# A change to a kernel

A Trainium2 kernel in raw Bass. Each change is traced through the code before it is run; then its result is given, and at the end why.

## The inputs

From the reference program:

~~~python
D_MODEL = 1024
BATCH = 1
SEQ = 512
DEPTH = 1
D_MIX = D_MODEL
HEAD_DIM = 64
RWKV_WIDTH = D_MIX // 2
SB_WIDTH = D_MIX - RWKV_WIDTH
RWKV_HEADS = RWKV_WIDTH // HEAD_DIM
SB_HEADS = SB_WIDTH // HEAD_DIM
DECAY_LORA = 64
ICLR_LORA = 64
SHIFT_COLS = 3 * RWKV_WIDTH + DECAY_LORA + ICLR_LORA
RWKV_COLS = SHIFT_COLS + RWKV_WIDTH
SB_COLS = 4 * SB_WIDTH
IN_COLS = RWKV_COLS + SB_COLS
Q_BLOCK = 128
NORM_EPS = 1e-6
GN_EPS = 64e-5
N_MIXERS = 4
CHUNK = 64
CONV_K = 5
PLE_DIM = 256
GDN_QK_HEADS = 8
GDN_V_HEADS = 16
GDN_HEAD_DIM = 128
GDN_KEY_WIDTH = GDN_QK_HEADS * GDN_HEAD_DIM
GDN_VAL_WIDTH = GDN_V_HEADS * GDN_HEAD_DIM
GDN_CONV_CH = 2 * GDN_KEY_WIDTH + GDN_VAL_WIDTH
GDN_IN = GDN_CONV_CH + GDN_VAL_WIDTH + 4 * GDN_V_HEADS
M2_D_INNER = 2 * D_MODEL
M2_HEAD_DIM = 64
M2_HEADS = M2_D_INNER // M2_HEAD_DIM
M2_GROUPS = 4
M2_HEADS_PER_GROUP = M2_HEADS // M2_GROUPS
M2_STATE = 128
M2_CONV_CH = M2_D_INNER + 2 * M2_GROUPS * M2_STATE
HG_EXPAND = 128
GLA_HEADS = 4
def setup_inputs(seed=0):
    out = dict(first_inputs(seed))
    for name, value in second_inputs(seed + 1).items():
        if name != "x":
            out[name + "_2"] = value
    return out
def setup_inputs(seed=0):
    import zlib
    import numpy as np
    out = dict(_drawn_inputs(seed))
    spreads = {}
    factors = {'decay_w2': 3.48,
     'k_k': 6.434,
     'k_a': 4.229,
     'rwkv_ln_w': 4.797,
     'rwkv_ln_b': 7.968,
     'sb_norm_g': 4.571,
     'gdn_norm_w_2': 5.218,
     'moe_b_group_2': 140.477,
     'moe_b_router_2': 18.805}
    for name, (base, spread) in spreads.items():
        noise = np.random.default_rng([zlib.crc32(name.encode()), seed]).standard_normal(out[name].shape)
        drawn = base * np.exp(spread * noise) if base else spread * noise
        out[name] = jnp.asarray(drawn.astype(out[name].dtype))
    for name, factor in factors.items():
        out[name] = (out[name] * factor).astype(out[name].dtype)
    return out
~~~

## The kernel

This version passes the check below. Parts that the changes do not touch are left out, as marked.

~~~python
from contextlib import ExitStack
import math
import numpy as np
import concourse.bass as bass
from concourse import mybir
F32 = mybir.dt.float32
BF16 = mybir.dt.bfloat16
U8 = mybir.dt.uint8
U32 = mybir.dt.uint32
I32 = mybir.dt.int32
ALU = mybir.AluOpType
ACT = mybir.ActivationFunctionType
X_AXIS = mybir.AxisListType.X
P = 128
SEQ, D = 512, 1024
NT = SEQ // P
ND = D // P
# ... lines 18 to 29 left out
NEXP, NGRP, EPG, HID = 32, 4, 8, 256
PLE = 256
# ... lines 32 to 40 left out
    def step(self, name=None):
        self.k += 1
        if name is not None:
            self.names[name] = self.k
        n, self.owed = 1 + self.owed, 0
        return self.sem, self.unit * n
# ... lines 47 to 57 left out
    def at(self, name, i=None):
        if "steps" in self.names or "per iteration" in self.names:
            return self.sem, self.value(self.names[name], i)
        return self.sem, self.value(self.names.get(name, 1), i)
    def last(self):
        return self.sem, self.value(self.k, self.i)
    def end(self, i=None):
        if i is None:
            return self.sem, self.unit * self.names.get("steps", 1)
        return self.sem, (i + 2) * (self.unit * (self.per or 1))
# ... lines 68 to 75 left out
def bcast(ap, n):
    return ap.unsqueeze(2).to_broadcast([ap.shape[0], ap.shape[1], n])
def repeat(ap, n):
    return ap.unsqueeze(1).to_broadcast([ap.shape[0], n, ap.shape[1]])
def build(nc, a, out, book):
# ... lines 81 to 91 left out
    ident = sb("ident", [P, P])
    ones = sb("ones", [P, P])
# ... lines 94 to 96 left out
    LT = sb("LT", [P, P])
# ... lines 98 to 106 left out
    arena = sb("arena", [P, 20480])
    mask_by, mask_of = sb("mask_by", [P, P], BF16), sb("mask_of", [P, P], BF16)
    ps = ctx.enter_context(nc.psum_tensor("ps", [P, 8, 512], F32))
    FIXED, FSLOTS = 4, P // 2
    FIXED_GROUPS = ((0, 32, 0), (32, 32, 0), (64, 32, 1), (96, 32, 1))
    GROUPS = ((0, 32, 0), (32, 32, 0), (64, 32, 0), (96, 32, 1))
    BIG = (NEXP - FIXED) // 2
    SMALL = NEXP - BIG
    MAXT = max((2 * SEQ + BIG * 95) // 96, (2 * SEQ * SMALL // NEXP + SMALL * 31) // 32)
    MAXIT = (MAXT + 1) // 2
    NTAB = 2 * MAXIT + 2
# ... lines 118 to 120 left out
    cut = [0]
    def take(*shape):
        n = math.prod(shape)
        ap = arena[:, cut[0]:cut[0] + n]
        cut[0] += n
        assert cut[0] <= arena.shape[1], cut[0]
        if len(shape) == 2:
            return ap.rearrange("p (a b) -> p a b", a=shape[0])
        if len(shape) == 3:
            return ap.rearrange("p (a b c) -> p a b c", a=shape[0], b=shape[1])
        if len(shape) == 4:
            return ap.rearrange("p (a b c d) -> p a b c d", a=shape[0], b=shape[1], c=shape[2])
        return ap
# ... lines 134 to 149 left out
    cut[0] = 7172
# ... lines 151 to 155 left out
    gate = sb("gate", [P, D])
# ... lines 157 to 173 left out
        for q, (c0, n) in enumerate(PIECES):
# ... lines 175 to 180 left out
        for name, at, n in PARAMS:
# ... lines 182 to 207 left out
        def link(ins, name=None):
            ins.then_inc(*su_pool.step(name))
            pool.wait_ge(*su_pool.last())
# ... lines 211 to 283 left out
        def link(ins, name=None):
            ins.then_inc(*su_dve.step(name))
            dve.wait_ge(*su_dve.last())
# ... lines 287 to 315 left out
        link(dve.scalar_tensor_tensor(out=gs, in0=modc[:, 8:16], scalar=1.0, in1=par[:, PAR_G:PAR_G + 8],
                                      op0=ALU.add, op1=ALU.mult), "scales")
# ... lines 318 to 325 left out
    cut[0] = 0
# ... lines 327 to 356 left out
    HALF = (slice(0, HD), slice(HD, P))
    QUARTER = [slice(r * QB, r * QB + QB) for r in range(4)]
    WID = [SEQ - j * P for j in range(NT)]
    OFF = (0, 512, 1024, 896)
# ... lines 361 to 408 left out
        for j, c0 in enumerate(wq_cols):
# ... lines 410 to 693 left out
        def link(ins, name=None):
            ins.then_inc(*S.step(name))
            act.wait_ge(*S.last())
        after(act, SETUP[:2])
        S = lo_act
# ... lines 699 to 714 left out
        S = rw_act
# ... lines 716 to 723 left out
            def weights(h):
                act.wait_ge(*rw_pe.at(f"sb R {h}", n))
                act.activation(wt[:, h, :], ZP[h], ACT.Exp).then_inc(*rw_act.step(f"sb weights {h}"))
# ... lines 727 to 817 left out
        def link(ins, name=None):
            ins.then_inc(*S.step(name))
            pool.wait_ge(*S.last())
        after(pool, SETUP)
        S = lo_pool
# ... lines 823 to 834 left out
        S = rw_pool
# ... lines 836 to 854 left out
        def link(ins, name=None):
            ins.then_inc(*S.step(name))
            dve.wait_ge(*S.last())
# ... lines 858 to 860 left out
        S = lo_dve
# ... lines 862 to 864 left out
        link(dve.scalar_tensor_tensor(out=lora, in0=lora, scalar=mu, in1=loraraw[:, 1:SEQ + 1], op0=ALU.mult, op1=ALU.add))
# ... lines 866 to 876 left out
        S = rw_dve
# ... lines 878 to 1000 left out
    cut[0] = 0
# ... lines 1002 to 1064 left out
        def link(ins, name=None):
            ins.then_inc(*o1_dve.step(name))
            dve.wait_ge(*o1_dve.last())
# ... lines 1068 to 1088 left out
    cut[0] = 0
# ... lines 1090 to 1130 left out
    gate_rows = nc.dram_tensor("gate_rows", (HD, SEQ), F32, kind="Internal").ap()
# ... lines 1132 to 1137 left out
    last = Stage(steps("last_head_products"), steps("last_head_vector"), steps("last_head_scalar"),
                 ago=Stage(loop.pe, loop.dve, loop.act, LOOPS - 1))
# ... lines 1140 to 1147 left out
    def across(m):
        for e in range(2):
            to, of = QUARTER[2 * e:2 * e + 2][::1 if m % 4 < 2 else -1]
# ... lines 1151 to 1156 left out
    def _(sp):
        sp.wait_ge(*o1_pe.at("y 3 1"))
        qkv_cols = ((0, 0, P), (P, D, P), (2 * P, 2 * D, 2 * P))
        for dst, c0, each in qkv_cols:
# ... lines 1161 to 1169 left out
        for d in range(2):
            rows = gate_rows.flatten().rearrange("(a n) -> a n", a=1)[:, 48 * d * SEQ:(48 * d + 2) * SEQ]
            sp.dma_start(XD[:, 2 * d:2 * d + 2, :].rearrange("p b t -> p (b t)"), rows.to_broadcast([P, 2 * SEQ])).then_inc(gr_in.sem, 16)
        sp.wait_ge(*first.pe.at("projected"))
        for dst, c0, each in qkv_cols:
# ... lines 1175 to 1177 left out
        def gate_sums_in(n):
            for d in range(2):
                at = slice((48 * d + 2 * n) * SEQ, (48 * d + 2 * n + 2) * SEQ) if isinstance(n, int) else bass.ds(n * 2 * SEQ + 48 * SEQ * d, 2 * SEQ)
                rows = gate_rows.flatten().rearrange("(a n) -> a n", a=1)[:, at]
# ... lines 1182 to 1200 left out
    def _(pe):
# ... lines 1202 to 1329 left out
        def levels(s, scan):
            for lv in range(1, LEVELS):
                top, joined = lv == LEVELS - 1, lv == LEVELS - 2
                for st in range(3):
                    if st < 2:
# ... lines 1335 to 1340 left out
                        if top:
                            for m in (0, 2, 1, 3, 4, 6, 5, 7):
                                to, of = HALF if m % 4 < 2 else HALF[::-1]
# ... lines 1344 to 1476 left out
        def link(ins, S, name=None):
            ins.then_inc(*S.step(name))
            act.wait_ge(*S.last())
        after(act, OUT1)
        S = ab_act
# ... lines 1482 to 1689 left out
    def _(dve):
        def link(ins, S, name=None):
            ins.then_inc(*S.step(name))
            dve.wait_ge(*S.last())
        after(dve, OUT1)
        S = ab_dve
# ... lines 1696 to 1713 left out
        def gate_sums():
            dve.wait_ge(*ab_pe.at("sums"))
            sums = ps[:, 1, 0:256].rearrange("p (t c) -> p t c", t=NT)
            link(dve.tensor_copy(pre[:, 3, :, :], sums[:, :, 0:32]), S)
            link(dve.tensor_copy(pre[:, 6, :, :], sums[:, :, 32:64]), S)
            link(dve.tensor_tensor(pre[:, 5, :, :], pre[:, 6, :, :], pre[:, 3, :, :], ALU.subtract), S, "sums")
# ... lines 1720 to 1725 left out
        def taps_of(s):
            if s.ago:
                dve.wait_ge(*s.dve.last())
            src = tapsof.rearrange("p n w j -> p n (w j)")[:, next_head(s, 1), :].rearrange("p a c -> p (a c)")
            link(dve.tensor_scalar(taps.rearrange("p w j -> p (w j)"), src, 1.0, None, ALU.mult), s.dve, "taps")
        def columns(s):
            two = next_head(s, 2)
            src = pre[:, 0:3, :, :].rearrange("p q t (d h) -> p (q t d) h", d=2)[:, :, two]
            link(dve.tensor_scalar(pcg[:, 0:3, :, :].rearrange("p q t (d e) -> p (q t d) e", d=2), src, 1.0, None, ALU.mult), s.dve, "columns")
        def scan_columns(s, scan):
            if scan:
                dve.wait_ge(*s.act.at(f"qS {NT - 1}", s.i))
            src = pre[:, 3:7, :, :].rearrange("p q t (d h) -> p (q t d) h", d=2)[:, :, next_head(s, 2)]
            dve.tensor_scalar(pcg[:, 3:7, :, :].rearrange("p q t (d e) -> p (q t d) e", d=2), src, 1.0, None, ALU.mult)\
               .then_inc(*s.dve.step("scan columns"))
        def convolve(s, j):
            raw = ps[:, 6 + PLACE[j] % 2, :]
            dve.wait_ge(*s.act.at(f"centre {j}", s.i))
            for w in (1, 3, 0, 4):
                off = w - TAPS // 2
                to = slice(max(0, -off), SEQ - max(0, off))
                of = slice(max(0, off), SEQ - max(0, -off))
# ... lines 1748 to 1980 left out
    cut[0] = 0
    sets = [take(6 * ND * HID), W[:].rearrange("p h n -> p (h n)")]
    lng, lnb = take(2, D), take(2, D)
# ... lines 1984 to 1987 left out
    rb = take(NGRP + NEXP)
    lg = take(NT, NGRP + NEXP)
    desc = take(EPG)
    ohg, gex, geq = take(NT, NGRP), take(NT, NGRP), take(NT, NGRP)
    prod = take(NT * NGRP, EPG)
    e8, e8b, eq8, oh1, oh2 = [take(NT, EPG) for _ in range(5)]
# ... lines 1994 to 2020 stand in the diff
    wpp = hTall[:, 0:2 * D].rearrange("p (k n) -> p k n", k=2)
    pT = hTall[:, 2 * D:3 * D].rearrange("p (k t) -> p k t", k=2)
    idxu = sb("idxu", [P, NTAB], U32)
    idxf = sb("idxf", [P, 2], U32)
    etab = sb("etab", [1, 2 * NTAB], I32)
    nit = sb("nit", [1, 1], I32)
# ... lines 2027 to 2029 left out
    yd = nc.dram_tensor("expert_rows", (2 * SEQ, D), F32, kind="Internal").ap()
    ring = [sets[1][:, 4096 * s:4096 * s + 4096].rearrange("p (k n) -> p k n", k=4) for s in range(3)]
    w_out2 = a["gdn_w_out_2"][0].rearrange("(k p) n -> p k n", p=P)
    o2_pe, o2_dve, o2_act, o2_pool = steps("out2_products"), steps("out2_vector"), steps("out2_scalar"), steps("out2_pool")
    o2_in = [sem(f"out2_weights_in{s}") for s in range(3)]
    ln_in, rt_in, x2_out, p_in = sem("layernorm_in"), sem("router_in"), sem("x2_rows_out"), sem("p_in")
    KW = ND * HID
    KINDS = ("gate", "up", "down")
    fixed_in = [[sem(f"fixed_{n}_in{b}") for b in range(2)] for n in KINDS]
# ... lines 2039 to 2046 stand in the diff
        t, h = bank // 2, bank % 2
        for k in range(lo, hi):
            pe.matmul(ps[:, bank, :], yT[:, k, t * P:(t + 1) * P], ring[0][:, k, 512 * h:512 * h + 512], start=(k == 0), stop=False)
    def layernorm(dve, act_steps, S, t, which, name, eps, halves):
        def link(ins, n=None):
            ins.then_inc(*S.step(n))
            dve.wait_ge(*S.last())
# ... lines 2054 to 2059 left out
        link(dve.scalar_tensor_tensor(out=xtok[:, t, :], in0=xtok[:, t, :], scalar=mv[:, t, 0:1], in1=lng[:, which, :],
                                      op0=ALU.subtract, op1=ALU.mult))
        dve.wait_ge(*act_steps.at(f"{name} rstd {t}"))
        link(dve.scalar_tensor_tensor(out=xtok[:, t, :], in0=xtok[:, t, :], scalar=lrs[:, t:t + 1], in1=lnb[:, which, :],
                                      op0=ALU.mult, op1=ALU.add), f"{name} {t}")
# ... lines 2065 to 2067 left out
        act.wait_ge(*S.last())
        act.activation(lrs[:, t:t + 1], lrs[:, t:t + 1], ACT.Exp, scale=-0.5).then_inc(*S.step(f"{name} rstd {t}"))
    @runs("sync")
# ... lines 2071 to 2077 stand in the diff
                sp.dma_start(x2d[k * SEQ + t * P:k * SEQ + (t + 1) * P, :], xtok[:, t, :]).then_inc(x2_out, 16)
        sp.wait_ge(*loop.pe.at("projected", LOOPS - 1))
        for c in range(4):
# ... lines 2081 to 2085 left out
            if c == 3:
                sp.wait_ge(*o2_pe.at("y 0"))
            sp.dma_start(ring[c % 3], w_out2[:, 4 * c:4 * c + 4, :]).then_inc(o2_in[c % 3], 16)
        for w in range(2):
            for dst, name in ((lng, "ln_g_2"), (lnb, "ln_b_2")):
                sp.dma_start(dst[:, w, :], flat(name)[:, w * D:(w + 1) * D].to_broadcast([P, D])).then_inc(ln_in, 16)
        for dst, name, c0, n in ((wr, "moe_w_group_2", 0, NGRP), (wr, "moe_w_router_2", NGRP, NEXP)):
# ... lines 2093 to 2100 stand in the diff
        sp.wait_ge(*o2_pe.at("y 2"))
        fixed_load(1, 2)
        for t in range(NT - 1):
            keep_rows(t)
        sp.wait_ge(*o2_pe.at(f"h {NT - 1}"))
# ... lines 2106 to 2112 stand in the diff
            pe.wait_ge(*o2_dve.at(f"x2 {t}"))
            for k in range(ND):
                mm = pe.transpose(ps[:, 2 * t + k // 4, P * (k % 4):P * (k % 4) + P], xtok[:, t, k * P:(k + 1) * P], ident[:])
            mm.then_inc(*o2_pe.step(f"x^T {t}"))
        def logits(t):
            pe.wait_ge(*o2_act.at(f"hT {t}"))
            for k in range(ND):
                mm = pe.matmul(ps[:, 0, NL * t:NL * t + NL], hT[:, k, t * P:(t + 1) * P], wr[:, k, :], start=(k == 0), stop=(k == ND - 1))
            return mm
        NL = NGRP + NEXP
        after(pe, GDN)
        for c in range(4):
            pe.wait_ge(o2_in[c % 3], 16 * (c // 3 + 1))
            for t in range(NT):
                if c == 3 and t == NT - 1:
                    turn_x2(0)
                for h in range(2):
# ... lines 2130 to 2135 left out
                    if c == 3:
                        mm.then_inc(*o2_pe.step(f"h {t}" if h else f"half {t}"))
            if c < 3:
                mm.then_inc(*o2_pe.step(f"y {c}"))
# ... lines 2140 to 2163 stand in the diff
            act.wait_ge(*o2_pe.at(f"x^T {t}"))
            act.activation(hT[:, :, t * P:(t + 1) * P], ps[:, 2 * t:2 * t + 2, :].rearrange("p b (k c) -> p (b k) c", k=4), ACT.Copy)\
               .then_inc(*o2_act.step(f"hT {t}"))
        after(act, GDN)
        rsqrt_of(act, o2_dve, o2_act, 0, "x2")
        rsqrt_of(act, o2_dve, o2_act, 1, "x2")
        keep_xT(0)
        rsqrt_of(act, o2_dve, o2_act, 2, "x2")
        keep_xT(1)
# ... lines 2173 to 2180 stand in the diff
        act.activation(dd, dd, ACT.Exp).then_inc(*o2_act.step("exp experts"))
        o2_act.close()
    @runs("gpsimd")
    def _(pool):
        after(pool, GDN)
        for j in range(EPG):
# ... lines 2187 to 2193 stand in the diff
        pool.wait_ge(*o2_pe.at(f"h {NT - 1}"))
        pool.memset(xg, 0.0).then_inc(*o2_pool.step("token rows zeroed"))
        o2_pool.close()
    ex = {e: steps(f"experts_{n}") for e, n in (("pe", "products"), ("dve", "vector"), ("act", "scalar"), ("pool", "pool"))}
    ex0 = {e: steps(f"fixed_tiles_{n}") for e, n in (("pe", "products"), ("dve", "vector"), ("act", "scalar"), ("pool", "pool"))}
    ex_w = [[steps(f"experts_{n}_in{b}", 16) for b in range(2)] for n in KINDS]
    ex_g = [sem(f"experts_tokens_in{b}") for b in range(2)]
    ex_y = [sem(f"experts_rows_out{b}") for b in range(2)]
# ... lines 2202 to 2205 left out
    def clamp(dve, b, i):
        S = of_tile("dve", i)
        dve.wait_ge(*of_tile("pe", i).at(f"gate {b}", i))
# ... lines 2209 to 2212 left out
        S = of_tile("dve", i)
# ... lines 2214 to 2219 left out
        S = of_tile("dve", i)
# ... lines 2221 to 2226 left out
    def _(dve):
        def link(ins, name=None):
            ins.then_inc(*o2_dve.step(name))
            dve.wait_ge(*o2_dve.last())
        def first_max(onehot, x, m, eq, n):
            link(dve.tensor_reduce(m, x, X_AXIS, ALU.max))
            link(dve.tensor_tensor(eq, x, bcast(m, n), ALU.is_equal))
            link(dve.tensor_tensor(eq, eq, repeat(desc[:, 0:n], NT), ALU.mult))
            link(dve.tensor_reduce(wa, eq, X_AXIS, ALU.max))
            link(dve.tensor_tensor(onehot, eq, bcast(wa, n), ALU.is_equal))
        after(dve, GDN)
        dve.wait_ge(ln_in, 64)
        for t in range(NT):
            def add_mixed(h):
                hs = slice(512 * h, 512 * h + 512)
                dve.wait_ge(*o2_pe.at(f"h {t}" if h else f"half {t}"))
                link(dve.scalar_tensor_tensor(out=xtok[:, t, hs], in0=xtok[:, t, hs], scalar=ALPHA, in1=ps[:, 2 * t + h, :],
                                              op0=ALU.mult, op1=ALU.add))
            layernorm(dve, o2_act, o2_dve, t, 0, "x2", LN_EPS, add_mixed)
        dve.wait_ge(*o2_pe.at("logits"))
        dve.wait_ge(rt_in, 64)
# ... lines 2248 to 2314 stand in the diff
        link(dve.tensor_tensor(picked, pick8, repeat(code, 2 * NT), ALU.mult))
        link(dve.tensor_reduce(st_, picked, X_AXIS, ALU.add))
        link(dve.tensor_scalar(ia, st_, 1024.0, None, ALU.is_ge))
# ... lines 2318 to 2326 stand in the diff
        link(dve.tensor_tensor(qk_, qk_, fac8, ALU.mult))
        link(dve.tensor_tensor(pk_, rd, qk_, ALU.subtract))
        link(dve.tensor_scalar(ia, ia, -96.0, 96.0, ALU.mult, ALU.add))
        link(dve.tensor_tensor(pk_, pk_, ia, ALU.add))
        link(dve.tensor_tensor(Ak, repeat(iota, 2 * NT), bcast(pk_, P), ALU.is_equal))
        link(dve.tensor_tensor(Bk, repeat(iota[:, 0:NTAB], 2 * NT), bcast(st_, NTAB), ALU.is_equal))
        link(dve.tensor_tensor(Bk, Bk, bcast(tok8, NTAB), ALU.mult), "rows")
# ... lines 2334 to 2336 left out
        dve.wait_ge(*ex0["pe"].at("indices"))
        link(dve.tensor_scalar(idxu[:], ps[:, 7, 0:NTAB], float(NOROW), None, ALU.add), "tokens")
        dve.wait_ge(*o2_act.at("exp groups"))
        link(dve.tensor_reduce(gsum4, gex, X_AXIS, ALU.add))
        dve.wait_ge(*o2_act.at("exp experts"))
# ... lines 2342 to 2351 left out
        n_it = iterations(dve)
        S = ex["dve"]
# ... lines 2354 to 2360 left out
    def iterations(eng):
        eng.wait_ge(*o2_dve.at("tables"))
# ... lines 2363 to 2366 left out
    def _(sp):
# ... lines 2368 to 2370 left out
        n_it = iterations(sp)
        for s in loads:
            s.credit(sp)
        with sp.Fori(0, n_it) as i:
            for s in loads:
                s.begin(i)
# ... lines 2377 to 2383 stand in the diff
            for s in loads:
# ... lines 2385 to 2402 stand in the diff
        S = ex0["pool"]
        pool.wait_ge(*o2_dve.at("fixed tokens"))
        pool.wait_ge(x2_out, 32 * NT)
        gather(0, idxf[:, 0:1], S, (fixed_g[0], 16))
        gather(1, idxf[:, 1:2], S, (fixed_g[1], 16))
        pool.wait_ge(*o2_dve.at("tokens"))
        pool.wait_ge(fixed_g[0], 16)
        pool.wait_ge(*ex0["pe"].at("first xg^T"))
        gather(0, idxu[:, 0:1], S, (ex_g[0], 16))
        pool.wait_ge(fixed_g[1], 16)
# ... lines 2413 to 2420 stand in the diff
        S.credit(pool)
        with pool.Fori(0, n_it) as i:
            S.begin(i)
            for b in range(2):
                pool.wait_ge(*ex["pe"].at(f"xg^T {b}", i if b else i - 1))
# ... lines 2426 to 2434 stand in the diff
        def turn(b):
# ... lines 2436 to 2445 stand in the diff
            for f in range(2):
                mm = pe.transpose(ps[:, 4, f * P:(f + 1) * P], gh[:, b, :].rearrange("p (c f) -> p f c", f=2)[:, f, :], ident[:])
            return mm
        def down(b, groups):
# ... lines 2450 to 2456 left out
        S = ex0["pe"]
        pe.wait_ge(fixed_g[0], 16)
        turn(0).then_inc(*S.step("first xg^T"))
        for b in range(2):
            o = 1 - b
# ... lines 2462 to 2468 stand in the diff
                    mm = pe.matmul(ps[:, 7, 0:NTAB], Ak[:, j, :], Bk[:, j, :], start=(j == 0), stop=(j == 2 * NT - 1))
                mm.then_inc(*S.step("indices"))
                pe.wait_ge(fixed_g[1], 16)
# ... lines 2472 to 2474 left out
            pe.wait_ge(*ex0["dve"].at(f"hidden {b}"))
            turn_hidden(b).then_inc(*S.step(f"h^T {b}"))
            pe.wait_ge(*ex0["act"].at(f"h^T {b}"))
            pe.wait_ge(fixed_in[2][b], 32)
            if b:
                pe.wait_ge(*ex0["dve"].at("y 0"))
            down(b, FIXED_GROUPS).then_inc(*S.step(f"down {b}"))
        S.close()
        o2_pe.close()
        n_it = iterations(pe)
        S = ex["pe"]
# ... lines 2486 to 2505 left out
    def _(act):
# ... lines 2507 to 2526 left out
        n_it = iterations(act)
        S = ex["act"]
# ... lines 2529 to 2533 left out
    yg = yTall.rearrange("p (t k d) -> p t k d", t=NT, k=2)
    co_in = [[sem(f"combine_in{t}_{k}") for k in range(2)] for t in range(NT)]
# ... lines 2536 to 2539 left out
    fin_pe, fin_dve, fin_act = steps("last_products"), steps("last_vector"), steps("last_scalar")
    co_pool = steps("combine_pool")
# ... lines 2542 to 2544 left out
    def _(pool):
        n_it = iterations(pool)
        for e in ("pe", "dve", "act"):
            pool.wait_ge(*ex[e].end(n_it - 1))
        for b in range(2):
            pool.wait_ge(ex_g[b], 16 * n_it + 16)
            pool.wait_ge(ex_y[b], 16 * n_it + 16)
        pool.tensor_tensor(spare2[:, 2:3], ones[:, 0:1], ones[:, 0:1], ALU.mult).then_inc(*co_pool.step("rows out"))
        co_pool.close()
# ... lines 2554 to 2565 stand in the diff
        sp.wait_ge(stores, 16 * len(PARTS))
# ... lines 2567 to 2575 stand in the diff
                for k in range(2):
                    mm = pe.matmul(ps[:, 2 * t + h, :], pT[:, k, t * P:(t + 1) * P], wpp[:, k, 512 * h:512 * h + 512], start=(k == 0),
                                   stop=(k == 1))
            mm.then_inc(*fin_pe.step(f"proj {t}"))
        def turn_x(t):
            pe.wait_ge(*fin_dve.at(f"x3 {t}"))
            pe.wait_ge(*fin_act.at(f"xT {t - 1}" if t else f"proj {NT - 1}"))
            for k in range(ND):
                mm = pe.transpose(ps[:, 6 + k // 4, P * (k % 4):P * (k % 4) + P], xtok[:, t, k * P:(k + 1) * P], ident[:])
            mm.then_inc(*fin_pe.step(f"x^T {t}"))
        turn_x(0)
        pe.wait_ge(fin_in, 16)
        for t in range(NT):
# ... lines 2589 to 2592 left out
            for h in range(2):
# ... lines 2594 to 2596 left out
                mm.then_inc(*fin_pe.step(f"gate {t}" if h else f"half {t}"))
                if h == 0 and t < NT - 1:
                    turn_x(t + 1)
        fin_pe.close()
    @runs("scalar")
    def _(act):
        def link(ins, name=None):
            ins.then_inc(*fin_act.step(name))
# ... lines 2605 to 2614 stand in the diff
               .then_inc(*fin_act.step(f"xT {t}"))
        def sigmoid_x(t, c0, n):
            act.wait_ge(*fin_dve.at(f"clamped {t} {c0}"))
# ... lines 2618 to 2626 left out
        for t, c0, n in PARTS:
# ... lines 2628 to 2632 left out
    def _(dve):
        def link(ins, name=None):
            ins.then_inc(*fin_dve.step(name))
            dve.wait_ge(*fin_dve.last())
# ... lines 2637 to 2648 left out
        n_it = iterations(dve)
# ... lines 2650 to 2684 left out
def compose(nc, names, shapes, dtypes):
    args = {n: nc.dram_tensor(f"in_{n}_dram", s, d, kind="ExternalInput").ap() for n, s, d in zip(names, shapes, dtypes)}
    return args, nc.dram_tensor("out_0_dram", (1, SEQ, D), F32, kind="ExternalOutput").ap()
# ... lines 2688 to 2707 left out
~~~

## The check

Each version is built for the chip and then run in the instruction-level simulator with its race detector on. The run must end, and the outputs must be finite and agree with the reference within bounds. A version can fail by a data race, a semaphore race, a deadlock, NaN or inf, wrong values, a read of memory that it has not written, or a refusal by the build. The simulator fills memory that was never written with NaN and refuses most reads of bytes that still belong to an earlier tile.

## Change 1, to the kernel above

~~~diff
--- before.py
+++ after.py
@@ -1994,27 +1994,25 @@
     gmax, gsum4, v1, v2, dd, wa, wb = [take(NT) for _ in range(7)]
     pick = take(2, NT, NEXP)
     both = take(NT, NEXP)
-    sums = take(NT + 1, NEXP)
     cnt, starts, held_by, key, pos, big, code = [take(NEXP) for _ in range(7)]
     iota = take(P)
     tok8 = take(2 * NT)
     rk, rd, lim, st_, qk_, pk_, ia, fac8, r3, neg = [take(2 * NT) for _ in range(10)]
-    etf = take(2 * NTAB)
-    tmp1 = take(MAXIT)
+    nf = take(1)
     cm, tiles2, ends2, starts2 = [take(2, NEXP) for _ in range(4)]
     picked = take(2 * NT, NEXP)
     rows_b = take(2 * NT, FIXED)
-    shared_at = cut[0]
+    pkf, rkf = take(2 * NT, FIXED), take(2 * NT)
+    cmpd, keyc = take(NEXP), take(1)
+    cmpt, etf, pidx = take(2, NEXP), take(2), take(1)
     gh = take(2, HID)
     hgT = take(2, 2, P)
-    ptok = arena[:, shared_at:shared_at + NT * PLE].rearrange("p (t c) -> p t c", t=NT)
+    ptok = lng[:, 0, :].rearrange("p (t c) -> p t c", t=NT)
     yTall = yT[:].rearrange("p k t -> p (k t)")
     hTall = hT[:].rearrange("p k t -> p (k t)")
     xg = yTall[:, 0:2 * D].rearrange("p (b d) -> p b d", b=2)
     xgT = yTall[:, 2 * D:4 * D].rearrange("p (b k t) -> p b k t", b=2, k=ND)
     yrow = yTall[:, 4 * D:6 * D].rearrange("p (b d) -> p b d", b=2)
-    cmp32 = yTall[:, 4 * D:4 * D + NEXP * NEXP].rearrange("p (a b) -> p a b", a=NEXP)
-    cmpt = yTall[:, 4 * D:4 * D + 2 * NTAB * NEXP].rearrange("p (a b) -> p a b", b=NEXP)
     Ak = yTall[:, 6 * D:7 * D].rearrange("p (j r) -> p j r", j=2 * NT)
     Bk = yTall[:, 7 * D:7 * D + 2 * NT * NTAB].rearrange("p (j n) -> p j n", j=2 * NT)
     rows_a = yTall[:, 7 * D + 512:8 * D].rearrange("p (j r) -> p j r", j=2 * NT)
@@ -2039,8 +2037,10 @@
     fin_p_in = sem("last_projection_in")
     def piece(b, j, lane):
         return sets[b][:, KW * (2 * j + lane):KW * (2 * j + lane) + KW]
-    def weights(b, j, lane):
-        return piece(b, j, lane).rearrange("p (k n) -> p k n", k=(ND, ND, 2)[j])
+    def fixed_piece(b, j, lane):
+        return hTall[:, KW * lane:KW * lane + KW] if (b, j) == (0, 0) else piece(b, j, lane)
+    def weights(b, j, lane, of=piece):
+        return of(b, j, lane).rearrange("p (k n) -> p k n", k=(ND, ND, 2)[j])
     def expert_rows(name, e):
         return a[name][0].rearrange("g e (p k) n -> (g e) p (k n)", p=P)[bass.ds(e, 1)].rearrange("a p n -> p (a n)")
     def first_part(pe, bank, lo, hi):
@@ -2071,7 +2071,7 @@
     def _(sp):
         def fixed_load(b, j):
             for lane in range(2):
-                sp.dma_start(piece(b, j, lane), expert_rows(f"moe_w_{KINDS[j]}_2", 2 * b + lane)).then_inc(fixed_in[j][b], 16)
+                sp.dma_start(fixed_piece(b, j, lane), expert_rows(f"moe_w_{KINDS[j]}_2", 2 * b + lane)).then_inc(fixed_in[j][b], 16)
         def keep_rows(t):
             sp.wait_ge(*o2_dve.at(f"x2 {t}"))
             for k in range(2):
@@ -2093,8 +2093,7 @@
             sp.dma_start(dst[:, :, c0:c0 + n], a[name][0].rearrange("(k p) n -> p k n", p=P)).then_inc(rt_in, 16)
         for name, c0, n in (("moe_b_group_2", 0, NGRP), ("moe_b_router_2", NGRP, NEXP)):
             sp.dma_start(rb[:, c0:c0 + n], flat(name).to_broadcast([P, n])).then_inc(rt_in, 16)
-        sp.dma_start(ptok, a["p_2"][0, 0].rearrange("(t p) c -> p t c", p=P)).then_inc(p_in, 16)
-        for j in range(3):
+        for j in range(1, 3):
             fixed_load(0, j)
         sp.wait_ge(*o2_pe.at("y 1"))
         fixed_load(1, 1)
@@ -2106,7 +2105,8 @@
         fixed_load(1, 0)
         keep_rows(NT - 1)
         sp.wait_ge(*o2_pe.at("logits"))
-        sp.dma_start(wpp, a["pe_w_proj_2"][0].rearrange("(k p) n -> p k n", p=P)).then_inc(fin_p_in, 16)
+        fixed_load(0, 0)
+        sp.dma_start(ptok, a["p_2"][0, 0].rearrange("(t p) c -> p t c", p=P)).then_inc(p_in, 16)
     @runs("tensor")
     def _(pe):
         def turn_x2(t):
@@ -2140,24 +2140,28 @@
         turn_x2(1)
         turn_x2(2)
         pe.wait_ge(rt_in, 64)
-        for t in range(NT - 1):
-            logits(t)
+        logits(0)
+        logits(1)
         turn_x2(NT - 1)
+        logits(2)
         logits(NT - 1).then_inc(*o2_pe.step("logits"))
-        pe.wait_ge(p_in, 16)
+        pe.wait_ge(*o2_dve.at("picks"))
+        for t in range(NT):
+            pe.matmul(ps[:, 7, (t + 1) * NEXP:(NT + 1) * NEXP].rearrange("p (n e) -> p n e", e=NEXP), ones[:], repeat(both[:, t, :], NT - t),
+                      start=(t == 0), stop=False, skip_group_check=True)
+        pe.matmul(ps[:, 7, 0:NT * NEXP], LT[:], both.rearrange("p t e -> p (t e)"), start=False, stop=True, skip_group_check=True)\
+          .then_inc(*o2_pe.step("ranks"))
         for k in range(2):
-            for t in range(NT):
-                mm = pe.transpose(ps[:, 4 + k, t * P:(t + 1) * P], ptok[:, t, k * P:(k + 1) * P], ident[:])
-        mm.then_inc(*o2_pe.step("p^T"))
-        pe.wait_ge(*o2_dve.at("picks"))
-        pe.matmul(ps[:, 7, 0:NT * NEXP], LT[:], both.rearrange("p t e -> p (t e)"), start=True, stop=False)
-        pe.wait_ge(*o2_dve.at("sums"))
-        pe.matmul(ps[:, 7, 0:NT * NEXP], ones[:], sums[:, 0:NT, :].rearrange("p t e -> p (t e)"), start=False, stop=True)
-        pe.matmul(ps[:, 7, NT * NEXP:(NT + 1) * NEXP], ones[:], sums[:, NT, :], start=True, stop=True).then_inc(*o2_pe.step("ranks"))
-        pe.wait_ge(*o2_dve.at("fixed rows"))
-        for j in range(2 * NT):
-            mm = pe.matmul(ps[0:FSLOTS, 6, 0:FIXED], rows_a[:, j, :], rows_b[:, j, :], start=(j == 0), stop=(j == 2 * NT - 1))
+            pe.wait_ge(*o2_dve.at(f"fixed rows {k}"))
+            for j in range(NT * k, NT * k + NT):
+                mm = pe.matmul(ps[0:FSLOTS, 6, 0:FIXED], rows_a[:, j, :], rows_b[:, j, :], start=(j == 0), stop=(j == 2 * NT - 1))
         mm.then_inc(*o2_pe.step("fixed indices"))
+        pe.wait_ge(*o2_dve.at("compared"))
+        pe.matmul(ps[:, 5, 0:NEXP], ones[0:NEXP, :], cmpd[0:NEXP, :], start=True, stop=True).then_inc(*o2_pe.step("order"))
+        pe.wait_ge(*o2_dve.at("table ends"))
+        for lane in range(2):
+            mm = pe.matmul(ps[0:1, 4, NTAB * lane:NTAB * lane + NTAB], etf[:, lane:lane + 1], ident[:, 0:NTAB], start=True, stop=True)
+        mm.then_inc(*o2_pe.step("table"))
     @runs("scalar")
     def _(act):
         def keep_xT(t):
@@ -2173,8 +2177,6 @@
         keep_xT(2)
         rsqrt_of(act, o2_dve, o2_act, 3, "x2")
         keep_xT(3)
-        act.wait_ge(*o2_pe.at("p^T"))
-        act.activation(pT, ps[:, 4:6, :], ACT.Copy).then_inc(*o2_act.step("p^T"))
         act.wait_ge(*o2_dve.at("shifted groups"))
         act.activation(gex, gex, ACT.Exp).then_inc(*o2_act.step("exp groups"))
         act.wait_ge(*o2_dve.at("v2 - v1"))
@@ -2187,7 +2189,7 @@
             pool.memset(desc[:, j:j + 1], float(EPG - j)).then_inc(*o2_pool.step())
         pool.iota(iota, [[1, P]], base=0, channel_multiplier=0, allow_small_or_imprecise_dtypes=True).then_inc(*o2_pool.step())
         pool.iota(tok8, [[P, 2 * NT]], base=-NOROW, channel_multiplier=1, allow_small_or_imprecise_dtypes=True).then_inc(*o2_pool.step())
-        pool.memset(sums[:, 0, :], 0.0).then_inc(*o2_pool.step())
+        pool.iota(pidx, [[0, 1]], base=0, channel_multiplier=1, allow_small_or_imprecise_dtypes=True).then_inc(*o2_pool.step())
         pool.memset(held_by, 0.0).then_inc(*o2_pool.step())
         pool.wait_ge(*o2_pool.last())
         pool.memset(held_by[:, 0:FIXED], float(FSLOTS)).then_inc(*o2_pool.step("constants"))
@@ -2248,67 +2250,81 @@
         dve.wait_ge(*o2_pool.at("constants"))
         link(dve.tensor_tensor(lg, ps[:, 0, 0:NT * (NGRP + NEXP)].rearrange("p (t c) -> p t c", t=NT), repeat(rb, NT), ALU.add))
         gl, el = lg[:, :, 0:NGRP], lg[:, :, NGRP:NGRP + NEXP]
-        first_max(ohg, gl, gmax, geq, NGRP)
-        link(dve.tensor_tensor(gex, gl, bcast(gmax, NGRP), ALU.subtract), "shifted groups")
-        for t in range(NT):
-            dve.tensor_tensor(prod[:, NGRP * t:NGRP * t + NGRP, :], el[:, t, :].rearrange("p (g j) -> p g j", g=NGRP),
-                              bcast(ohg[:, t, :], EPG), ALU.mult).then_inc(*o2_dve.step())
-        dve.wait_ge(*o2_dve.last())
+        def by_group(ap):
+            return ap.rearrange("p t (g j) -> p t g j", g=NGRP)
+        def over_experts(ap):
+            return ap.unsqueeze(3).to_broadcast([P, NT, NGRP, EPG])
+        def over_groups(ap):
+            return ap.unsqueeze(2).to_broadcast([P, NT, NGRP, EPG])
+        ROUND = 1.5 * 2.0 ** 23
+        def nearest(out, x):
+            link(dve.tensor_scalar(out, x, ROUND, ROUND, ALU.add, ALU.subtract))
+        link(dve.tensor_reduce(gmax, gl, X_AXIS, ALU.max))
+        link(dve.tensor_tensor(gex, gl, bcast(gmax, NGRP), ALU.subtract))
+        link(dve.scalar_tensor_tensor(out=geq, in0=gex, scalar=0.0, in1=repeat(desc[:, 0:NGRP], NT), op0=ALU.is_equal, op1=ALU.mult),
+             "shifted groups")
+        link(dve.tensor_reduce(wa, geq, X_AXIS, ALU.max))
+        link(dve.tensor_tensor(ohg, geq, bcast(wa, NGRP), ALU.is_equal))
+        link(dve.tensor_tensor(prod.rearrange("p (t g) j -> p t g j", t=NT), by_group(el), over_experts(ohg), ALU.mult))
         link(dve.tensor_reduce(e8, prod.rearrange("p (t g) j -> p t j g", t=NT), X_AXIS, ALU.add))
         first_max(oh1, e8, v1, eq8, EPG)
         link(dve.scalar_tensor_tensor(out=e8b, in0=oh1, scalar=-1e30, in1=e8, op0=ALU.mult, op1=ALU.add))
         first_max(oh2, e8b, v2, eq8, EPG)
+        link(dve.tensor_tensor(e8b, oh1, oh2, ALU.add))
+        link(dve.tensor_tensor(by_group(both), over_experts(ohg), over_groups(e8b), ALU.mult), "picks")
         for k, oh in ((0, oh1), (1, oh2)):
-            for t in range(NT):
-                dve.tensor_tensor(pick[:, k, t, :].rearrange("p (g j) -> p g j", g=NGRP), bcast(ohg[:, t, :], EPG),
-                                  repeat(oh[:, t, :], NGRP), ALU.mult).then_inc(*o2_dve.step())
+            dve.tensor_tensor(by_group(pick[:, k, :, :]), over_experts(ohg), over_groups(oh), ALU.mult).then_inc(*o2_dve.step())
         dve.wait_ge(*o2_dve.last())
-        link(dve.tensor_tensor(both, pick[:, 0, :, :], pick[:, 1, :, :], ALU.add), "picks")
-        for t in range(NT):
-            link(dve.tensor_tensor(sums[:, t + 1, :], sums[:, t, :], both[:, t, :], ALU.add), "sums")
         pick8 = pick.rearrange("p k t e -> p (k t) e")
         link(dve.tensor_tensor(rows_b, pick8[:, :, 0:FIXED], bcast(tok8, FIXED), ALU.mult))
         link(dve.tensor_tensor(dd, v2, v1, ALU.subtract), "v2 - v1")
+        ranks = ps[:, 7, 0:NT * NEXP].rearrange("p (t e) -> p t e", t=NT)
         dve.wait_ge(*o2_pe.at("ranks"))
         for k in range(2):
-            dve.tensor_tensor(picked[:, NT * k:NT * k + NT, :], pick[:, k, :, :],
-                              ps[:, 7, 0:NT * NEXP].rearrange("p (t e) -> p t e", t=NT), ALU.mult).then_inc(*o2_dve.step())
+            dve.tensor_tensor(pkf[:, NT * k:NT * k + NT, :], pick[:, k, :, 0:FIXED], ranks[:, :, 0:FIXED], ALU.mult).then_inc(*o2_dve.step())
         dve.wait_ge(*o2_dve.last())
-        link(dve.tensor_reduce(rk, picked, X_AXIS, ALU.add))
-        link(dve.tensor_tensor(rows_a, repeat(iota[:, 0:FSLOTS], 2 * NT), bcast(rk, FSLOTS), ALU.is_equal), "fixed rows")
+        link(dve.tensor_reduce(rkf, pkf, X_AXIS, ALU.add))
+        for k in range(2):
+            js = slice(NT * k, NT * k + NT)
+            dve.tensor_tensor(rows_a[:, js, :], repeat(iota[:, 0:FSLOTS], NT), bcast(rkf[:, js], FSLOTS), ALU.is_equal)\
+               .then_inc(*o2_dve.step(f"fixed rows {k}"))
         link(dve.tensor_tensor(cnt, ps[:, 7, NT * NEXP:(NT + 1) * NEXP], held_by, ALU.subtract))
         link(dve.tensor_scalar(cnt, cnt, 0.0, None, ALU.max))
         link(dve.scalar_tensor_tensor(out=key, in0=cnt, scalar=float(NEXP), in1=iota[:, 0:NEXP], op0=ALU.mult, op1=ALU.subtract))
-        link(dve.tensor_tensor(cmp32, repeat(key, NEXP), bcast(key, NEXP), ALU.is_gt))
+        link(dve.tensor_tensor(cmpd[0:NEXP, :], key[0:NEXP, :], ident[0:NEXP, 0:NEXP], ALU.mult))
+        link(dve.tensor_reduce(keyc[0:NEXP, :], cmpd[0:NEXP, :], X_AXIS, ALU.add))
+        link(dve.tensor_scalar(cmpd[0:NEXP, :], key[0:NEXP, :], keyc[0:NEXP, 0:1], None, ALU.is_lt), "compared")
         dve.wait_ge(*o2_pe.at("fixed indices"))
         for lane in range(2):
             dve.tensor_scalar(idxf[FSLOTS * lane:FSLOTS * lane + FSLOTS, :], ps[0:FSLOTS, 6, lane:FIXED:2], float(NOROW), None, ALU.add)\
                .then_inc(*o2_dve.step("fixed tokens"))
-        link(dve.tensor_reduce(pos, cmp32, X_AXIS, ALU.add))
-        link(dve.tensor_scalar(big, pos, float(BIG), None, ALU.is_lt))
-        link(dve.tensor_tensor(cm[:, 0, :], big, cnt, ALU.mult))
+        place = ps[:, 5, 0:NEXP]
+        dve.wait_ge(*o2_pe.at("order"))
+        link(dve.scalar_tensor_tensor(out=cm[:, 0, :], in0=place, scalar=float(BIG), in1=cnt, op0=ALU.is_lt, op1=ALU.mult))
         link(dve.tensor_tensor(cm[:, 1, :], cnt, cm[:, 0, :], ALU.subtract))
-        link(dve.tensor_scalar(cm[:, 1, :], cm[:, 1, :], 3.0, None, ALU.mult))
-        link(dve.tensor_scalar(tiles2, cm, 0.0, None, ALU.is_gt))
-        for j in range(1, 6):
-            link(dve.scalar_tensor_tensor(out=tiles2, in0=cm, scalar=float(96 * j), in1=tiles2, op0=ALU.is_gt, op1=ALU.add))
+        for L, m in ((0, 96), (1, 32)):
+            dve.tensor_scalar(tiles2[:, L, :], cm[:, L, :], (m - 1) / 2, 1.0 / m, ALU.add, ALU.mult).then_inc(*o2_dve.step())
+        dve.wait_ge(*o2_dve.last())
+        nearest(tiles2, tiles2)
         for L in range(2):
-            link(dve.tensor_tensor_scan(ends2[:, L, :], ones[:, 0:NEXP], tiles2[:, L, :], 0.0, ALU.mult, ALU.add))
-        link(dve.tensor_tensor(etf[0:1, 0:1], ends2[0:1, 0, NEXP - 1:NEXP], ends2[0:1, 1, NEXP - 1:NEXP], ALU.max))
-        link(dve.tensor_scalar(tmp1[0:1, 0:MAXIT], iota[0:1, 0:MAXIT], 2.0, etf[0:1, 0:1], ALU.mult, ALU.is_lt))
-        link(dve.tensor_reduce(etf[0:1, 0:1], tmp1[0:1, 0:MAXIT], X_AXIS, ALU.add))
-        link(dve.tensor_copy(nit[:], etf[0:1, 0:1]))
-        for L in range(2):
-            dve.tensor_tensor(cmpt[0:1, L * NTAB:(L + 1) * NTAB, :], bcast(iota[0:1, 0:NTAB], NEXP), repeat(ends2[0:1, L, :], NTAB), ALU.is_ge)\
-               .then_inc(*o2_dve.step())
+            dve.tensor_tensor_scan(ends2[:, L, :], ones[:, 0:NEXP], tiles2[:, L, :], 0.0, ALU.mult, ALU.add).then_inc(*o2_dve.step())
         dve.wait_ge(*o2_dve.last())
-        link(dve.tensor_reduce(etf[0:1, :], cmpt[0:1, :, :], X_AXIS, ALU.add))
-        link(dve.tensor_scalar(etab[:], etf[0:1, :], float(NEXP - 1), None, ALU.min), "tables")
+        link(dve.tensor_scalar(cmpt, ends2, pidx[:, 0:1], None, ALU.is_le))
+        link(dve.tensor_reduce(etf, cmpt, X_AXIS, ALU.add), "table ends")
+        link(dve.tensor_tensor(nf[0:1, :], ends2[0:1, 0, NEXP - 1:NEXP], ends2[0:1, 1, NEXP - 1:NEXP], ALU.max))
+        link(dve.tensor_scalar(nf[0:1, :], nf[0:1, :], 0.5, 0.25, ALU.mult, ALU.add))
+        nearest(nit[:], nf[0:1, :])
+        dve.wait_ge(*o2_pe.at("table"))
+        link(dve.tensor_scalar(etab[:], ps[0:1, 4, 0:2 * NTAB], float(NEXP - 1), None, ALU.min), "tables")
+        link(dve.tensor_scalar(big, place, float(BIG), None, ALU.is_lt))
         link(dve.tensor_tensor(starts2, ends2, tiles2, ALU.subtract))
-        link(dve.tensor_tensor(starts, starts2[:, 0, :], starts2[:, 1, :], ALU.subtract))
+        link(dve.scalar_tensor_tensor(out=starts, in0=starts2[:, 0, :], scalar=1024.0, in1=starts2[:, 1, :], op0=ALU.add, op1=ALU.subtract))
         link(dve.tensor_tensor(starts, starts, big, ALU.mult))
-        link(dve.tensor_tensor(starts, starts, starts2[:, 1, :], ALU.add))
-        link(dve.scalar_tensor_tensor(out=code, in0=big, scalar=1024.0, in1=starts, op0=ALU.mult, op1=ALU.add))
+        link(dve.tensor_tensor(code, starts, starts2[:, 1, :], ALU.add))
+        for k in range(2):
+            dve.tensor_tensor(picked[:, NT * k:NT * k + NT, :], pick[:, k, :, :], ranks, ALU.mult).then_inc(*o2_dve.step())
+        dve.wait_ge(*o2_dve.last())
+        link(dve.tensor_reduce(rk, picked, X_AXIS, ALU.add))
         link(dve.tensor_reduce(lim, pick8[:, :, 0:FIXED], X_AXIS, ALU.add))
         link(dve.scalar_tensor_tensor(out=rd, in0=lim, scalar=-float(FSLOTS), in1=rk, op0=ALU.mult, op1=ALU.add))
         link(dve.tensor_scalar(neg, rd, 0.0, -4096.0, ALU.is_lt, ALU.mult))
@@ -2318,9 +2334,8 @@
         link(dve.scalar_tensor_tensor(out=st_, in0=ia, scalar=-1024.0, in1=st_, op0=ALU.mult, op1=ALU.add))
         link(dve.tensor_scalar(fac8, ia, -2.0, 3.0, ALU.mult, ALU.add))
         link(dve.tensor_tensor(r3, rd, fac8, ALU.mult))
-        link(dve.tensor_scalar(qk_, r3, 96.0, None, ALU.is_ge))
-        for j in range(2, 6):
-            link(dve.scalar_tensor_tensor(out=qk_, in0=r3, scalar=float(96 * j), in1=qk_, op0=ALU.is_ge, op1=ALU.add))
+        link(dve.tensor_scalar(qk_, r3, -95.0 / 2, 1.0 / 96, ALU.add, ALU.mult))
+        nearest(qk_, qk_)
         link(dve.tensor_tensor(st_, st_, qk_, ALU.add))
         link(dve.tensor_tensor(st_, st_, neg, ALU.add))
         link(dve.tensor_scalar(fac8, ia, 64.0, 32.0, ALU.mult, ALU.add))
@@ -2377,7 +2392,8 @@
             for b in range(2):
                 e = [expert(2 * i + b, lane) for lane in range(2)]
                 for j in range(3):
-                    sp.wait_ge(*ex0["pe"].at(f"{KINDS[j]} {b}"))
+                    if (b, j) != (0, 0):
+                        sp.wait_ge(*ex0["pe"].at(f"{KINDS[j]} {b}"))
                     sp.wait_ge(*ex["pe"].at(f"{KINDS[j]} {b}", i - 1))
                     for lane in range(2):
                         sp.dma_start(piece(b, j, lane), expert_rows(f"moe_w_{KINDS[j]}_2", e[lane])).then_inc(*ex_w[j][b].step("in"))
@@ -2385,18 +2401,20 @@
                 s.close()
     @runs("gpsimd")
     def _(pool):
-        def column(dst, src, S):
+        def column(dst, src, S, made=None):
             pool.tensor_tensor(spare2[:, 0:1], ones[:, 0:1], ones[:, 0:1], ALU.mult).then_inc(*S.step())
             pool.tensor_copy(icol[:, dst:dst + 1], src).then_inc(*S.step())
             pool.wait_ge(*S.last())
+            if made:
+                pool.wait_ge(*made)
             pool.tensor_tensor(spare2[:, 1:2], ones[:, 0:1], ones[:, 0:1], ALU.mult).then_inc(*S.step())
         def gather(b, src, S, then):
             column(b, src, S)
             pool.indirect_dma_start(out=xg[:, b, :], out_offset=None, in_=x2d,
                                     in_offset=bass.IndirectOffsetOnAxis(ap=icol[:, b:b + 1], axis=0),
                                     bounds_check=2 * SEQ - 1, oob_is_err=False).then_inc(*then)
-        def scatter(b, src, S, then):
-            column(2 + b, src, S)
+        def scatter(b, src, S, made, then):
+            column(2 + b, src, S, made)
             pool.indirect_dma_start(out=yd, out_offset=bass.IndirectOffsetOnAxis(ap=icol[:, 2 + b:3 + b], axis=0),
                                     in_=yrow[:, b, :], in_offset=None,
                                     bounds_check=2 * SEQ - 1, oob_is_err=False).then_inc(*then)
@@ -2413,8 +2431,7 @@
         pool.wait_ge(*ex0["pe"].at("xg^T 1"))
         gather(1, idxu[:, 1:2], S, (ex_g[1], 16))
         for b in range(2):
-            pool.wait_ge(*ex0["dve"].at(f"y {b}"))
-            scatter(b, idxf[:, b:b + 1], S, (ex_y[b], 16))
+            scatter(b, idxf[:, b:b + 1], S, ex0["dve"].at(f"y {b}"), (ex_y[b], 16))
         S.close()
         n_it = iterations(pool)
         S = ex["pool"]
@@ -2426,9 +2443,8 @@
                 pool.wait_ge(*ex0["pe"].end())
                 pool.wait_ge(*S.last())
                 gather(b, idxu[:, bass.ds(2 * i + 2 + b, 1)], S, (ex_g[b], 16))
-                pool.wait_ge(*ex["dve"].at(f"y {b}", i))
                 pool.wait_ge(ex_y[b], 16 * (i + 1))
-                scatter(b, idxu[:, bass.ds(2 * i + b, 1)], S, (ex_y[b], 16))
+                scatter(b, idxu[:, bass.ds(2 * i + b, 1)], S, ex["dve"].at(f"y {b}", i), (ex_y[b], 16))
             S.close()
     @runs("tensor")
     def _(pe):
@@ -2436,10 +2452,10 @@
             for k in range(ND):
                 mm = pe.transpose(ps[:, k // 4, P * (k % 4):P * (k % 4) + P], xg[:, b, :].rearrange("p (c k) -> p k c", k=ND)[:, k, :], ident[:])
             return mm
-        def projection(b, j, groups):
+        def projection(b, j, groups, of=piece):
             for k in range(ND):
                 for c0, m, lane in groups:
-                    mm = pe.matmul(ps[c0:c0 + m, 2 + j, 0:HID], xgT[:, b, k, c0:c0 + m], weights(b, j, lane)[:, k, :], start=(k == 0),
+                    mm = pe.matmul(ps[c0:c0 + m, 2 + j, 0:HID], xgT[:, b, k, c0:c0 + m], weights(b, j, lane, of)[:, k, :], start=(k == 0),
                                    stop=(k == ND - 1))
             return mm
         def turn_hidden(b):
@@ -2462,7 +2478,7 @@
             pe.wait_ge(*ex0["act"].at("xg^T 1" if b else "first xg^T"))
             for j in range(2):
                 pe.wait_ge(fixed_in[j][b], 32)
-                projection(b, j, FIXED_GROUPS).then_inc(*S.step(f"{KINDS[j]} {b}"))
+                projection(b, j, FIXED_GROUPS, fixed_piece).then_inc(*S.step(f"{KINDS[j]} {b}"))
             if b == 0:
                 pe.wait_ge(*o2_dve.at("rows"))
                 for j in range(2 * NT):
@@ -2554,12 +2570,13 @@
     @runs("sync")
     def _(sp):
         n_it = iterations(sp)
+        sp.wait_ge(*ex0["pe"].at("gate 0"))
+        sp.dma_start(wpp, a["pe_w_proj_2"][0].rearrange("(k p) n -> p k n", p=P)).then_inc(fin_p_in, 16)
         sp.wait_ge(*ex["pe"].at("down 0", n_it - 1))
         sp.dma_start(wpg, a["pe_w_gate_2"][0].rearrange("(k p) n -> p k n", p=P)).then_inc(fin_in, 16)
         sp.wait_ge(*co_pool.at("rows out"))
         for t in range(NT):
-            for k in range(2):
-                sp.dma_start(yg[:, t, k, :], yd[k * SEQ + t * P:k * SEQ + (t + 1) * P, :]).then_inc(co_in[t][k], 16)
+            sp.dma_start(yg[:, t, 0, :], yd[t * P:(t + 1) * P, :]).then_inc(co_in[t][0], 16)
         for t, c0, n in PARTS:
             sp.wait_ge(*fin_dve.at(f"out {t} {c0}"))
             sp.dma_start(out[0, t * P:(t + 1) * P, c0:c0 + n], xtok[:, t, c0:c0 + n]).then_inc(stores, 16)
@@ -2567,9 +2584,14 @@
     @runs("tensor")
     def _(pe):
         n_it = iterations(pe)
+        pe.wait_ge(*ex["act"].end(n_it - 1))
+        pe.wait_ge(p_in, 16)
+        for k in range(2):
+            for t in range(NT):
+                mm = pe.transpose(ps[:, k, t * P:(t + 1) * P], ptok[:, t, k * P:(k + 1) * P], ident[:])
+        mm.then_inc(*fin_pe.step("p^T"))
         pe.wait_ge(*ex["dve"].end(n_it - 1))
-        pe.wait_ge(*ex["act"].end(n_it - 1))
-        pe.wait_ge(*o2_act.at("p^T"))
+        pe.wait_ge(*fin_act.at("p^T"))
         pe.wait_ge(fin_p_in, 16)
         for t in range(NT):
             for h in range(2):
@@ -2605,10 +2627,16 @@
             act.wait_ge(*fin_act.last())
         n_it = iterations(act)
         act.wait_ge(*ex["pe"].end(n_it - 1))
+        act.wait_ge(*fin_pe.at("p^T"))
+        act.activation(pT, ps[:, 0:2, :], ACT.Copy).then_inc(*fin_act.step("p^T"))
         for t in range(NT):
             act.wait_ge(*fin_pe.at(f"proj {t}"))
             act.activation(pproj[:, t, :].rearrange("p (h c) -> p h c", h=2), ps[:, 2 * t:2 * t + 2, :], ACT.Copy)\
                .then_inc(*fin_act.step(f"proj {t}"))
+            if t == 0:
+                act.wait_ge(*co_pool.at("rows out"))
+                for i in range(NT):
+                    act.dma_start(yg[:, i, 1, :], yd[SEQ + i * P:SEQ + (i + 1) * P, :]).then_inc(co_in[i][1], 16)
         def keep_x(t):
             act.wait_ge(*fin_pe.at(f"x^T {t}"))
             act.activation(xT[:, t, :, :].rearrange("p k c -> p (k c)").rearrange("p (h c) -> p h c", h=2), ps[:, 6:8, :], ACT.Copy)\
~~~

### Trace

1. Hunks in diff order.
 - Buffers: `sums`, `tmp1`, `cmp32` and the wide `etf` go. `nf`, `pkf`, `rkf`, `cmpd`, `keyc`, a small `cmpt`, `etf` and `pidx` come. `ptok` moves onto `lng[:, 0, :]`.
 - `fixed_piece` puts the gate weights of (0,0) in `hTall`. Their load and the `ptok` load follow "logits", and `wpp` moves to the last sync block.
 - PE: logits reordered, ranks rebuilt in bank 7, fixed indices split by k, "order" in bank 5, "table" in bank 4, p^T moved to the end.
 - Pool: `pidx` iota; in `scatter` the index copy precedes the y wait.
 - DVE: group picks with 3 free dims, rounding instead of compare chains, new order and table.
 - sp loop: one ex0 wait dropped. The end: `yg` loads split between sp and act, p^T in banks 0 and 1.

2. Space. Removed are 5*32=160, 2*38=76 and 18 words. Added are 1+32+8+32+1+64+2+1=141. NTAB: BIG=14, SMALL=18, MAXT=max(2354//96=24, 1134//32=35)=35, MAXIT=18, NTAB=38. The arena use shrinks, and `gh` and `hgT` keep 1024 words of their own.

3. `ptok` on `lng[:, 0, :]`: 4*256=1024=D, which fits. Could the DMA overwrite layernorm weights still in use? sp waits for "logits". Its last matmuls wait for `hT 3`, then x^T 3, then `x2 3`, whose DVE reads of `lng[:, 0]` came before. The printed x2 call passes `which` 0. The final layernorm call is left out, but `lng` has a second row for it.

4. `hTall` for gate weights: KW=2048, lanes 0:2048 and 2048:4096, all of hT. Readers of hT are the logits matmuls, finished at "logits". PE reads the weights after `fixed_in[0][0]` reaches 32, given by two DMAs of 16. `wpp` (0:2048) is loaded after `ex0["pe"].at("gate 0")`, when both lanes have been read. `pT` (2048:3072) is written after `ex["pe"].end` and p^T, which are later still on PE. No overlap is left open.

5. The dropped wait in the sp loop: piece (0,0) of sets[0] now has no ex0 reader, since projection receives `fixed_piece`. The loop's own reader is covered by `gate 0` at i-1. The first write comes after "tables", long after the GDN users.

6. Logits: `logits(2)` waits for `hT 2`; `turn_x2(3)` needs `x2 3`, which needs only `h 3` and the act rsqrt. Nothing there waits for logits, so no cycle. Banks 6 and 7 for x^T 3 do not touch bank 0.

7. Ranks. t=0 writes columns 32:160 with start, t=1 64:160, t=2 96:160, t=3 128:160, without start. Block n thus holds the totals of all t<n, and block 4 all four. Then LT adds on 0:128. Does 0:32 hold stale data? The Trainium skill's PSUM page says that a `first_mm` clears the bits over the whole bank, so LT overwrites 0:32 and accumulates on 32:128. Counts at 128:160 are complete when "ranks" fires, as matmuls finish in order. The last matmul on those columns has no stop; the stop flag has no hardware effect by that page, and `skip_group_check=True` is passed. Whether the builder demands more is not shown.

8. Banks 4 to 7. Bank 7's earlier reader hT 3 precedes picks. Bank 6 likewise. Bank 5 and bank 4 last held x^T 2, read by `hT 2`, which PE waited for. DVE reads bank 7 while PE writes 6, 5 or 4: different banks. DVE's late reads of `place` (bank 5), ranks (7) and the table (4) all precede "rows". Which banks `down` uses is left out, but it and `turn_hidden` (bank 4) come after PE's "rows" wait. `turn(0)` uses only 0 and 1.

9. Picks: `by_group(el)` has strides 36, 8, 1, and both broadcasts are t, g, j. The skill's scalar-operands page gives tensor_tensor three 3-D patterns, and the partition dimension is carried separately, so three free dims fit. `geq` is made before "shifted groups" lets act overwrite `gex`. `both` = ohg*(oh1+oh2) equals the former sum of picks.

10. Fixed rows: `rkf` is zero for a token outside the fixed experts, while `rows_b` is zero there too, so no false entry. `rows_b` is linked before the rows_a steps. PE takes j 0..3 after step 0 and 4..7 after step 1.

11. Order: on partition p `keyc` is key[p]; `cmpd[p,e]` is key[e]<key[p]. The sum over 32 partitions counts the larger keys, as before. Matmul K=32, N=32 is legal. The STT on `place` has one PSUM input, with cnt in SBUF.

12. Rounding. Big: (0+47.5)/96=0.495 to 0, 1 gives 0.505 to 1, 96 gives 1.495 to 1, 97 to 2. Small: 0 gives 0.484, 1 gives 0.516, 32 gives 1.484. All are ceilings. `nit`: max 35 gives 17.75 to 18, max 34 gives 17.25 to 17. `qk_`: 95 to 0, 96 to 1. A suspicion: negative r3 gives, for -192, -2 instead of 0. `neg` adds -4096 to `st_`, so no column of Bk matches either way. The VectorE page states fp32 compute, which the trick needs between its two operations.

13. Table: `cmpt` counts ends <= p on partition p; PE with ident[:,0:38] lays etf out as a row, lanes at 0:38 and 38:76 of bank 4. The second start clears bits, not data, and nothing accumulates. `pidx` is written before "constants", which DVE awaited. PE waits "compared" then "table ends"; DVE waits "fixed indices", "order", "table": the same sequence, no cycle. `code`: (s0+1024-s1)*big+s1 equals the old value.

14. Scatter: the wait `ex_y[b]` at 16*(i+1) still precedes the overwrite of `icol[:, 2+b]`. `made` stands before the last dummy op and the DMA, so yrow is complete. i=0 waits 16, from the fixed scatter. DVE's y does not depend on anything pool issues after it.

15. The end: p^T writes banks 0, 1 after `ex["act"].end`, the readers of xg^T. DVE may still read its own banks, those of down. The proj matmuls then wait for `ex["dve"].end` and fin_act "p^T". Act's `yg` DMAs wait "rows out", which covers pe, dve, act and both scatter semaphores. Each `co_in[t][k]` still has one DMA. Pool's wait chain does not include fin_act, so no deadlock.

16. Weighing: no fault was found. The riskiest access is the read of bank 7 columns 128:160 from a group whose closing matmul does not cover them; the in-order matmuls with "ranks" on the last, plus `skip_group_check`, close it. Remaining doubt lies in left-out lines that may overlay hTall or `lng[:, 0]`. The forecast is a pass.

Verdict before the run: it passes the check (chance of passing: 79 in 100).

### Result

The version passed the check.

## Why change 1 passed

A near version produced NaN or inf:

~~~text
NonfiniteError: expert_rows has 129024 nan elements, 98.4375%
~~~

From that version to this one:

~~~diff
--- before.py
+++ after.py
@@ -2257,5 +2257,5 @@
         def over_groups(ap):
             return ap.unsqueeze(2).to_broadcast([P, NT, NGRP, EPG])
-        ROUND = 2.0 ** 23
+        ROUND = 1.5 * 2.0 ** 23
         def nearest(out, x):
             link(dve.tensor_scalar(out, x, ROUND, ROUND, ALU.add, ALU.subtract))
~~~

The place most likely to break is `nearest(qk_, qk_)`. Its argument, `(r3 - 47.5) / 96`, is negative for every `r3` from 0 to 47. The rule is fp32 arithmetic: spacing is 1 in [2^23, 2^24) but 0.5 just below 2^23. The skill's VectorE page gives the FP32 compute.

With `ROUND = 2.0 ** 23`, `r3 = 0` gives -0.495 and rounds to -0.5, as does every `r3` up to 23. `st_` becomes a half-integer, equals no entry of `iota[:, 0:NTAB]`, and that row of `Bk` is zero. The token enters no expert tile and its row of `yd` is never scattered. This hits non-fixed ranks 0 to 23 in big experts and 0 to 7 in small ones (`r3` is three times the rank).

`ROUND = 1.5 * 2.0 ** 23` keeps sums on both sides of it in the spacing-1 range, so -0.495 becomes 0. The other two uses have positive arguments (at least 47.5/96 or 15.5/32 for the tiles, 0.25 for `nit`), so either constant serves there.

The message's 129024 elements are 126 rows of 1024, out of 128: likely one 128-row load of `yd`. Low ranks dominate early token blocks, which likely explains so large a share. The message names no instruction.

On a chip. No chip run of this version is shown, and a pass in the simulator leaves that open.

The trace in hindsight. The decisive place is step 12, which reaches it only in part. It tests `qk_` at 95 and 96 and at the negative -192, but not at `r3` from 0 to 47, where a valid token's argument is negative and, up to 23, the 1.5 factor matters. Its "fp32 compute, which the trick needs" leaves out the spacing. Step 16 calls the bank 7 read the riskiest access, while the near version broke in the rounding. The pass settles, for the simulator, the doubt about the group in step 7 and the overlays feared in step 16. Step 8 rested partly on the left-out banks of `down`, and step 3 on the left-out final layernorm call.

To carry over. When a compare chain is replaced by adding and subtracting a large fp32 constant, check the sign of the argument over all valid inputs: with 2^23 a negative argument lands where the spacing is 0.5, and 1.5 * 2^23 avoids this for small arguments of either sign.
